# A change to a kernel

A Trainium2 kernel in Tile. Each change is traced through the code before it is run; then its result is given, and at the end why.

## The inputs

From the reference program:

~~~python
D_MODEL = 2048
BATCH = 1
SEQ = 256
DEPTH = 1
ATTN_HEADS = 8
HEAD_DIM = 128
ATTN_WIDTH = ATTN_HEADS * HEAD_DIM
CONV_WIDTH = D_MODEL // 2
CONV_K = 3
MOBA_BLOCK = 256
MOBA_TOP_K = 3
QUERY_CHUNK = 64
D_FF = 4 * D_MODEL
PLE_DIM = 256
RMS_EPS = 1e-6
IN_SIZES = (ATTN_WIDTH, ATTN_WIDTH, ATTN_WIDTH, CONV_WIDTH, CONV_WIDTH, CONV_WIDTH, D_MODEL, D_MODEL)
IN_COLS = sum(IN_SIZES)
kernel_name = 'hybrid_moba_shortconv_block'
_drawn_inputs = setup_inputs
def setup_inputs(seed: int = 0) -> dict:
    key = jax.random.key(seed)
    ks = jax.random.split(key, 16)
    f32 = jnp.float32
    def nrm(k, shape, scale):
        return jax.random.normal(k, shape, f32) * scale
    def gain(k, shape):
        return 1.0 + 0.05 * jax.random.normal(k, shape, f32)
    return {
        'x': nrm(ks[0], (BATCH, SEQ, D_MODEL), 1.0),
        'p': nrm(ks[1], (DEPTH, BATCH, SEQ, PLE_DIM), 1.0),
        'g_mix': gain(ks[2], (DEPTH, D_MODEL)),
        'w_in': nrm(ks[3], (DEPTH, D_MODEL, IN_COLS), D_MODEL ** -0.5),
        'g_q': gain(ks[4], (DEPTH, HEAD_DIM)),
        'g_k': gain(ks[5], (DEPTH, HEAD_DIM)),
        'w_conv': nrm(ks[6], (DEPTH, CONV_K, CONV_WIDTH), CONV_K ** -0.5),
        'w_attn_out': nrm(ks[7], (DEPTH, ATTN_WIDTH, D_MODEL), ATTN_WIDTH ** -0.5),
        'w_conv_out': nrm(ks[8], (DEPTH, CONV_WIDTH, D_MODEL), CONV_WIDTH ** -0.5),
        'w_o': nrm(ks[9], (DEPTH, D_MODEL, D_MODEL), D_MODEL ** -0.5),
        'g_mlp': gain(ks[10], (DEPTH, D_MODEL)),
        'w_up': nrm(ks[11], (DEPTH, D_MODEL, D_FF), D_MODEL ** -0.5),
        'w_down': nrm(ks[12], (DEPTH, D_FF, D_MODEL), D_FF ** -0.5),
        'g_ple': gain(ks[13], (DEPTH, D_MODEL)),
        'w_ple_gate': nrm(ks[14], (DEPTH, D_MODEL, D_MODEL), D_MODEL ** -0.5),
        'w_ple_proj': nrm(ks[15], (DEPTH, PLE_DIM, D_MODEL), PLE_DIM ** -0.5),
    }
def setup_inputs(seed=0):
    import zlib
    import numpy as np
    out = dict(_drawn_inputs(seed))
    spreads = {}
    factors = {'g_q': 8.0, 'g_k': 8.0, 'g_ple': 23.076}
    for name, (base, spread) in spreads.items():
        noise = np.random.default_rng([zlib.crc32(name.encode()), seed]).standard_normal(out[name].shape)
        drawn = base * np.exp(spread * noise) if base else spread * noise
        out[name] = __import__('jax').numpy.asarray(drawn.astype(out[name].dtype))
    for name, factor in factors.items():
        out[name] = (out[name] * factor).astype(out[name].dtype)
    return out
~~~

## The kernel

This version passes the check below.

~~~python
from contextlib import ExitStack
import concourse.bass as bass
import concourse.tile as tile
from concourse import mybir
from concourse.masks import make_causal_mask, make_identity
from concourse._compat import with_exitstack
F32 = mybir.dt.float32
F32R = mybir.dt.float32r
AF = mybir.ActivationFunctionType
ALU = mybir.AluOpType
AX = mybir.AxisListType
PSUM = bass.MemoryType.PSUM
N_SLOT = 50
P = 128
S = 256
D = 2048
NT = S // P
HEADS = 8
HD = 128
CW = 512
KU = 4
UNIT = 2048
HALF = UNIT // 2
EPS = 1e-6
SCALE = HD ** -0.5
MASKED = -3.0e38
G_MIX, G_MLP, G_PLE, G_Q, G_K, W_CONV = 0, 16, 32, 48, 49, 50
N_VEC = W_CONV + 24
@with_exitstack
def hybrid_block_kernel(ctx: ExitStack, tc: tile.TileContext, ins: dict, out: bass.AP):
    nc = tc.nc
    const = ctx.enter_context(tc.tile_pool(name="const", bufs=1))
    wp = ctx.enter_context(tc.tile_pool(name="wp", bufs=7))
    bp = ctx.enter_context(tc.tile_pool(name="bp", bufs=N_SLOT))
    sm = ctx.enter_context(tc.tile_pool(name="sm", bufs=2))
    pp = ctx.enter_context(tc.tile_pool(name="pp", bufs=1, space=PSUM))
    dram = ctx.enter_context(tc.tile_pool(name="dram", bufs=1, space=bass.MemoryType.DRAM))
    def slot(shape, dtype, name):
        return bp.tile(shape, dtype, tag="slot", name=name)
    banks = {"acc": [0, 1, 2, 3, 4, 5], "tr": [6, 7]}
    def psum(kind, shape, name):
        i = banks[kind].pop(0)
        banks[kind].append(i)
        return pp.tile(shape, F32, tag=f"b{i}", name=name)
    def bank(name):
        return psum("acc", [P, CW], name)
    ordered = [False]
    def inorder(ins):
        return tc.keep_in_program_order(ins) if ordered[0] else ins
    def act(*args, **kw):
        return inorder(nc.scalar.activation(*args, **kw))
    def mm(*args, **kw):
        return inorder(nc.tensor.matmul(*args, **kw))
    def load(*args):
        return inorder(nc.sync.dma_start(*args))
    class vec_ops:
        def __getattr__(self, name):
            return lambda *args, **kw: inorder(getattr(nc.vector, name)(*args, **kw))
    dve = vec_ops()
    vec = const.tile([P, N_VEC], F32, name="vec")
    nc.scalar.dma_start(vec, ins["vec"])
    half = const.tile([P, 8], F32, name="half")
    dve.memset(half, -0.5)
    warm = const.tile([P, 8], F32, name="warm")
    act(warm, half, AF.Copy)
    ident = const.tile([P, P], F32, name="ident")
    make_identity(nc, ident)
    ones = const.tile([P, P], F32, name="ones")
    nc.gpsimd.memset(ones, 1.0)
    mask = const.tile([P, 3, P], F32, name="mask")
    make_causal_mask(nc, mask[:, 0, :], MASKED)
    nc.gpsimd.memset(mask[:, 1, :], 0.0)
    make_causal_mask(nc, mask[:, 2, :], MASKED)
    def col(i):
        return vec[:, i:i + 1]
    def rsqrt_mean(dst, sumsq, n, k):
        dve.tensor_scalar(dst, sumsq, 1.0 / n, EPS, op0=ALU.mult, op1=ALU.add)
        nc.gpsimd.tensor_tensor(dst, dst, half[:, :k], op=ALU.pow)
    def split(hi, lo, src, gain=None):
        if gain is None:
            act(hi, src, AF.Copy)
            dve.tensor_sub(lo, src, hi.bitcast(F32))
        else:
            act(hi, src, AF.Copy, scale=gain)
            dve.scalar_tensor_tensor(lo, src, gain, hi.bitcast(F32), op0=ALU.mult, op1=ALU.subtract)
    def xsplit(xs, k, src, gain=None):
        x = slot([P, 2, S], F32R, "x")
        split(x[:, 0, :], x[:, 1, :], src, gain)
        xs[k] = x
    pending = []
    def run_pending(n):
        for _ in range(min(n, len(pending))):
            pending.pop(0)()
    def split_half(raw, step=HALF, between=None):
        hi = wp.tile([P, HALF], F32R, tag="hi", name="w_hi")
        lo = wp.tile([P, HALF], F32R, tag="lo", name="w_lo")
        for i in range(0, HALF, step):
            if between:
                between(i // step)
            split(hi[:, i:i + step], lo[:, i:i + step], raw[:, i:i + step])
        return hi, lo
    def load_unit(w):
        raw = wp.tile([P, UNIT], F32, tag="raw", name="raw", bufs=3)
        load(raw, w)
        return [split_half(raw[:, h * HALF:(h + 1) * HALF]) for h in range(2)]
    def load_half(w):
        raw = wp.tile([P, HALF], F32, tag="raw", name="raw", bufs=3)
        load(raw, w)
        return split_half(raw)
    def load_rows(w):
        raw = wp.tile([P, UNIT], F32, tag="raw", name="raw", bufs=3)
        load(raw.rearrange("p (n f) -> p n f", n=4), w.rearrange("n p f -> p n f"))
        src = raw.rearrange("p (n k m) -> p k n m", n=4, k=KU)
        halves = []
        for h in range(2):
            hi = wp.tile([P, HALF], F32R, tag="hi", name="w_hi")
            lo = wp.tile([P, HALF], F32R, tag="lo", name="w_lo")
            view = [t.rearrange("p (k n m) -> p k n m", n=4, k=2) for t in (hi, lo)]
            for j in range(2):
                split(view[0][:, j], view[1][:, j], src[:, 2 * h + j])
            halves.append((hi, lo))
        return halves
    def rows(units, xs, name, pops=1):
        nu = len(units)
        ps = [bank(f"ps_{name}_{t}") for t in range(NT)]
        for u, unit in enumerate(units):
            wt = unit()
            for j in range(KU):
                k = KU * u + j
                hi, lo = (p[:, (j % 2) * CW:(j % 2 + 1) * CW] for p in wt[j // 2])
                for t in range(NT):
                    xh, xl = (xs[k][:, i, t * P:(t + 1) * P] for i in range(2))
                    mm(ps[t], xh, hi, start=k == 0, stop=False)
                    mm(ps[t], xh, lo, start=False, stop=False)
                    mm(ps[t], xl, hi, start=False, stop=k == KU * nu - 1)
            run_pending(pops)
        return ps
    def qkv(c, loader=load_unit):
        return [lambda u=u: loader(ins["w_qkv"][c, u]) for u in range(4)]
    def tiles(wname, n, us=range(4)):
        w = ins[wname]
        return [lambda u=u: load_rows(w[n:n + 4, :, u * CW:(u + 1) * CW]) for u in us]
    def tile_of(wt, part, i):
        return wt[i // 8][part][:, (i % 8) * P:(i % 8 + 1) * P]
    def cols(wt, xs, name, at=0, nk=16, flush=None):
        ps = bank(f"ps_{name}")
        def high(k):
            mm(ps, tile_of(wt, 0, at + k), xs[k].rearrange("p a s -> p (a s)"), start=k == 0, stop=k == nk - 1)
        for k in range(nk - 1):
            if k == flush:
                run_pending(len(pending))
            high(k)
        for k in range(nk):
            mm(ps[:, S:], tile_of(wt, 1, at + k), xs[k][:, 0, :], start=False, stop=False)
        high(nk - 1)
        return ps
    def total(dst, ps):
        act(dst, ps[:, S:], AF.Copy)
        dve.tensor_add(dst, ps[:, :S], dst)
    def temp(name):
        return sm.tile([P, S], F32, tag="temp", name=name, bufs=8)
    def square_sum(ss, i, src):
        if i == 0:
            act(ss, src, AF.Square)
        else:
            sq = sm.tile([P, 2, S], F32, tag="sq", name="sq", bufs=1)
            act(sq, src, AF.Square)
            dve.tensor_add(ss, ss, sq)
    def rstd_columns(ss, name):
        ps = psum("tr", [P, NT], f"ps_ss_{name}")
        for t in range(NT):
            for i in range(2):
                mm(ps[:, t:t + 1], ss[:, i, t * P:(t + 1) * P], ones[:, 0:1], start=i == 0, stop=i == 1)
        rstd = const.tile([P, NT], F32, name=f"rstd_{name}")
        rsqrt_mean(rstd, ps, D, NT)
        return rstd
    def rstd_rows(rstd, name):
        diag = slot([P, NT, P], F32, f"diag_{name}")
        for t in range(NT):
            dve.tensor_scalar_mul(diag[:, t, :], ident, rstd[:, t:t + 1])
        ps = psum("tr", [P, S], f"ps_rstd_{name}")
        mm(ps, ones, diag.rearrange("p t s -> p (t s)"), start=True, stop=True)
        row = const.tile([P, S], F32, name=f"rstd_row_{name}")
        act(row, ps, AF.Copy)
        return row
    xT, st0, xraw = {}, {}, {}
    ss0 = slot([P, 2, S], F32, "ss0")
    def load_first(w):
        raw = wp.tile([P, UNIT], F32, tag="raw", name="raw", bufs=3)
        at = len(xraw)
        for i in range(KU):
            load(raw[:, i * CW:(i + 1) * CW], w[:, i * CW:(i + 1) * CW])
            if i % 2 == 0:
                u = at + i // 2
                xraw[u] = slot([P, 2, S], F32, f"x_{u}")
                src = ins["xT"][u].rearrange("p (k s) -> p k s", s=S)
                if u == 0:
                    for k in range(2):
                        load(xraw[u][:, k, :], src[:, k, :])
                else:
                    load(xraw[u], src)
        def split_x(k):
            xsplit(xT, k, xraw[k // 2][:, k % 2, :], col(G_MIX + k))
        return [split_half(raw[:, h * HALF:(h + 1) * HALF], CW, lambda i: split_x(2 * (at + h) + i)) for h in range(2)]
    def x_stats():
        for u in range(8):
            pending.append(lambda u=u: square_sum(ss0, u, xraw[u]))
        pending.append(lambda: st0.update(col=rstd_columns(ss0, "mix")))
        pending.append(lambda: st0.update(row=rstd_rows(st0["col"], "mix")))
    qs, ks, vs = {}, {}, {}
    def tokens(ps, name):
        parts = []
        for t in range(NT):
            raw = slot([P, CW], F32, f"{name}_{t}")
            act(raw, ps[t], AF.Copy, scale=st0["col"][:, t:t + 1])
            parts.append(raw)
        return parts
    def qk_evac(ps, name):
        parts = tokens(ps, name)
        ssq = sm.tile([P, NT, 4], F32, tag="ssqh", name=f"ssq_{name}")
        for t in range(NT):
            junk = sm.tile([P, HD], F32, tag="junk", name="junk", bufs=1)
            for h in range(4):
                act(junk, parts[t][:, h * HD:(h + 1) * HD], AF.Square, accum_out=ssq[:, t, h:h + 1])
        rinv = sm.tile([P, NT, 4, 1], F32, tag="rinvh", name=f"rinv_{name}")
        rsqrt_mean(rinv.rearrange("p t h o -> p (t h o)"), ssq.rearrange("p t h -> p (t h)"), HD, NT * 4)
        for t in range(NT):
            heads = parts[t].rearrange("p (h d) -> p h d", d=HD)
            dve.tensor_mul(heads, heads, rinv[:, t].to_broadcast([P, 4, HD]))
        return parts
    attnT = {}
    def head(h):
        c, o = h // 4, (h % 4) * HD
        st = {}
        def qk_transpose():
            ps = psum("tr", [P, 2, S], f"tr_qk_{h}")
            for i, src in enumerate((qs[c], ks[c])):
                for t in range(NT):
                    nc.tensor.transpose(ps[:, i, t * P:(t + 1) * P], src[t][:, o:o + HD], ident)
            qk = slot([P, 2, S], F32, f"qkT_{h}")
            for i, g in enumerate((G_Q, G_K)):
                act(qk[:, i, :], ps[:, i, :], AF.Copy, scale=col(g))
            st["qk"] = qk
        def scores():
            qk = st["qk"]
            ps = psum("tr", [P, 3, P], f"ps_s_{h}")
            mm(ps[:, 0, :], qk[:, 0, :P], qk[:, 1, :P], start=True, stop=True)
            mm(ps[:, 1:3, :], qk[:, 0, P:], qk[:, 1, :], start=True, stop=True)
            s = slot([P, 3, P], F32, f"s_{h}")
            dve.scalar_tensor_tensor(s, ps, SCALE, mask, op0=ALU.mult, op1=ALU.add)
            nmax = sm.tile([P, NT], F32, tag="nmax", name=f"nmax_{h}")
            den = sm.tile([P, NT], F32, tag="den", name=f"den_{h}")
            for t, part in enumerate((s[:, 0, :], s[:, 1:3, :].rearrange("p a b -> p (a b)"))):
                dve.tensor_reduce(nmax[:, t:t + 1], part, axis=AX.X, op=ALU.max, negate=True)
                act(part, part, AF.Exp, bias=nmax[:, t:t + 1], accum_out=den[:, t:t + 1])
            dve.reciprocal(den, den)
            dve.tensor_scalar_mul(s[:, 0, :], s[:, 0, :], den[:, 0:1])
            dve.tensor_scalar_mul(s[:, 1:3, :], s[:, 1:3, :], den[:, 1:2])
            st["p"] = s
        def p_transpose():
            ps = psum("tr", [P, 3, P], f"tr_p_{h}")
            for i in range(3):
                nc.tensor.transpose(ps[:, i, :], st["p"][:, i, :], ident)
            pT = slot([P, 3, P], F32, f"pT_{h}")
            act(pT, ps, AF.Copy)
            st["pT"] = pT
        def values():
            pT = st["pT"]
            ps = psum("tr", [P, S], f"ps_o_{h}")
            mm(ps, vs[c][0][:, o:o + HD], pT[:, 0:2, :], start=True, stop=False)
            mm(ps[:, P:], vs[c][1][:, o:o + HD], pT[:, 2, :], start=False, stop=True)
            xsplit(attnT, h, ps)
        pending.extend((qk_transpose, scores, p_transpose, values))
    for c in range(2):
        if c == 0:
            ps_q = rows(qkv(0, load_first), xT, "q0")
            x_stats()
            ps_k = rows(qkv(2), xT, "k0", pops=3)
            qs[c], ks[c] = qk_evac(ps_q, "q0"), qk_evac(ps_k, "k0")
        else:
            qs[c] = qk_evac(rows(qkv(1), xT, "q1"), "q1")
            ks[c] = qk_evac(rows(qkv(3), xT, "k1"), "k1")
        vs[c] = tokens(rows(qkv(4 + c), xT, f"v{c}"), f"v{c}")
        for h in range(4 * c, 4 * c + 4):
            head(h)
    w_in = ins["w_in"]
    row0 = st0["row"]
    convT = {}
    for j in range(8):
        cc, cx, cb = temp("cc"), temp("cx"), temp("cb")
        for i, dst in ((1, cc), (2, cx), (0, cb)):
            total(dst, cols(load_unit(w_in[8 * i + j]), xT, f"conv{i}_{j}"))
            dve.tensor_mul(dst, dst, row0)
            run_pending(1)
        u = sm.tile([P, S + 2], F32, tag="u", name=f"u_{j}")
        nc.gpsimd.memset(u[:, 0:2], 0.0)
        dve.tensor_mul(u[:, 2:], cc, cx)
        y = temp("y")
        act(y, u[:, 2:], AF.Copy, scale=col(W_CONV + 16 + j))
        dve.scalar_tensor_tensor(y, u[:, 1:S + 1], col(W_CONV + 8 + j), y, op0=ALU.mult, op1=ALU.add)
        dve.scalar_tensor_tensor(y, u[:, 0:S], col(W_CONV + j), y, op0=ALU.mult, op1=ALU.add)
        dve.tensor_mul(y, y, cb)
        xsplit(convT, j, y)
    def transposed(n, src, done):
        ps = psum("tr", [P, 2, S], f"tr_{n}")
        for i in range(2):
            o = (n + i) % 4 * P
            for t in range(NT):
                nc.tensor.transpose(ps[:, i, t * P:(t + 1) * P], src[t][:, o:o + P], ident)
        done(n, ps)
    mT = {}
    def split_m(n, ps):
        for i in range(2):
            xsplit(mT, n + i, ps[:, i, :])
    for c in range(4):
        gates = []
        for i in range(2):
            ps = rows(tiles("w_in", 24 + 16 * i + 4 * c), xT, f"g{i}_{c}", pops=2)
            g = [slot([P, CW], F32, f"g{i}_{c}_{t}") for t in range(NT)]
            for t in range(NT):
                act(g[t], ps[t], AF.Sigmoid, scale=st0["col"][:, t:t + 1])
            gates.append(g)
        run_pending(len(pending))
        for i, xs in enumerate((attnT, convT)):
            ps = rows(tiles("w_branch", 4 * c, range(2 * i, 2 * i + 2)), xs, f"y{i}_{c}")
            for t in range(NT):
                dve.tensor_mul(gates[i][t], ps[t], gates[i][t])
        for t in range(NT):
            dve.tensor_add(gates[0][t], gates[0][t], gates[1][t])
        for n in (4 * c, 4 * c + 2):
            pending.append(lambda n=n, m=gates[0]: transposed(n, m, split_m))
    r = {}
    def add_to_r(n, src):
        dst = r[n // 2][:, n % 2, :]
        for i in range(2):
            dve.tensor_add(dst, src[:, i * S:(i + 1) * S], dst)
    for u in range(8):
        r[u] = slot([P, 2, S], F32, f"r_{u}")
        load(r[u], ins["xT"][u].rearrange("p (k s) -> p k s", s=S))
    hT = {}
    ss1 = slot([P, 2, S], F32, "ss1")
    r_kept = [dram.tile([P, 2, S], F32, tag=f"r{u}", name=f"r_kept_{u}") for u in range(4)]
    for n in range(16):
        add_to_r(n, cols(load_unit(ins["w_o"][n]), mT, f"o_{n}", flush=12))
        xsplit(hT, n, r[n // 2][:, n % 2, :], col(G_MLP + n))
        if n % 2 == 1:
            square_sum(ss1, n // 2, r[n // 2])
            if n // 2 < 4:
                nc.gpsimd.dma_start(r_kept[n // 2], r[n // 2])
    hP = {}
    row1 = None
    ss2 = slot([P, 2, S], F32, "ss2")
    uT, u_raw, wS, sums, wU, evac = {}, {}, {}, {}, {}, {}
    banks["acc"], banks["tr"] = [4, 5, 6], [2, 3]
    prod = {}
    units = []
    for q in range(4):
        units += [("up", i) for i in range(16 * q + (q > 0), 16 * q + 16 + (q < 3))]
        units += [("dn", (q, n)) for n in range(8, 16)]
    up_at = {i: g for g, (kind, i) in enumerate(units) if kind == "up"}
    NU = len(units)
    todo = [(j, i) for j in range(32) for i in range(3)]
    after = []
    for g in range(NU):
        some = []
        while todo and len(some) < (1 if g < 88 else 2) and up_at[2 * todo[0][0] + 1] + 3 <= g:
            some.append(todo.pop(0))
        after.append(some)
    assert not todo
    def load_raw(g):
        if g < NU:
            kind, i = units[g]
            w = ins["w_up"][i] if kind == "up" else ins["w_down"][16 * i[0] + i[1]]
            wU[g] = [wp.tile([P, UNIT], F32, tag="raw", name="raw", bufs=3)]
            load(wU[g][0], w)
    def split_unit(g, h):
        if g < NU:
            raw = wU[g][0]
            wU[g].append(split_half(raw[:, h * HALF:(h + 1) * HALF]))
    def half_tiles(name):
        return tuple(wp.tile([P, HALF], F32R, tag=t, name=f"{name}_{t}") for t in ("hi", "lo"))
    def load_pair(j):
        q, k = j // 8, 2 * (j % 8)
        raw = wp.tile([P, 4, CW], F32, tag="raw", name="raw_s", bufs=3)
        for i, (n, d) in enumerate(((0, 0), (4, 1), (4, 0), (0, 1))):
            src = ins["w_down"][16 * q + n:16 * q + n + 4, :, (k + d) * P:(k + d + 1) * P]
            load(raw[:, i, :].rearrange("p (n m) -> p n m", n=4), src.rearrange("n p m -> p n m"))
        wS[j] = {"raw": raw}
    def both(w, names, hi, lo):
        for i, name in enumerate(names):
            w[name] = hi[:, i * CW:(i + 1) * CW], lo[:, i * CW:(i + 1) * CW]
    def split_part(j, i):
        w = wS[j]
        if i == 0:
            raw = w["raw"]
            hi, lo = half_tiles("b")
            flat = raw[:, 0:2, :].rearrange("p a f -> p (a f)")
            split(hi, lo, flat)
            both(w, ("B11", "B22"), hi, lo)
            sum_u(j)
            t = wp.tile([P, 2, CW], F32, tag="t", name="t13", bufs=2)
            dve.tensor_sub(t, raw[:, 0:2, :], raw[:, 2:3, :].to_broadcast([P, 2, CW]))
            w["t13"] = t
        elif i == 1:
            raw, t = w["raw"], w["t13"]
            hi, lo = half_tiles("t13")
            split(hi, lo, t.rearrange("p a f -> p (a f)"))
            both(w, ("T1", "T3"), hi, lo)
            t2 = wp.tile([P, 2, CW], F32, tag="t", name="t24", bufs=2)
            dve.tensor_add(t2[:, 0, :], raw[:, 1, :], t[:, 0, :])
            dve.tensor_sub(t2[:, 1, :], t2[:, 0, :], raw[:, 3, :])
            hi, lo = (slot([P, CW], F32R, f"b21_{n}") for n in range(2))
            split(hi, lo, raw[:, 3, :])
            w["B21"] = hi, lo
            w["t24"] = t2
        else:
            hi, lo = half_tiles("t24")
            split(hi, lo, w["t24"].rearrange("p a f -> p (a f)"))
            both(w, ("T2", "T4"), hi, lo)
    def sum_u(j):
        a11, a12, a21, a22 = (u_raw[2 * j + k][:, t * P:(t + 1) * P] for t in range(2) for k in range(2))
        s = slot([P, 4, P], F32, "s_raw")
        dve.tensor_add(s[:, 0, :], a21, a22)
        dve.tensor_sub(s[:, 1, :], s[:, 0, :], a11)
        dve.tensor_sub(s[:, 2, :], a11, a21)
        dve.tensor_sub(s[:, 3, :], a12, s[:, 1, :])
        hi, lo = (slot([P, 4, P], F32R, f"s_{i}") for i in range(2))
        split(hi, lo, s)
        for i in range(4):
            sums[j, f"S{i + 1}"] = hi[:, i, :], lo[:, i, :]
    PRODUCTS = ((("P1", "A11", "B11"), ("P3", "S4", "B22")), (("P5", "S1", "T1"), ("P7", "S3", "T3")),
                (("P2", "A12", "B21"), ("P6", "S2", "T2"), ("P4", "A22", "T4")))
    def pair_part(j, i):
        for name, a, b in PRODUCTS[i]:
            if j == 0:
                prod[name] = pp.tile([P, CW], F32, tag=f"b{int(name[1]) - 1}", name=name)
            if a[0] == "A":
                at = slice((int(a[1]) - 1) * P, int(a[1]) * P)
                xh, xl = (uT[2 * j + int(a[2]) - 1][:, h, at] for h in range(2))
            else:
                xh, xl = sums[j, a]
            wh, wl = wS[j][b]
            mm(prod[name], xh, wh, start=j == 0, stop=False)
            mm(prod[name], xh, wl, start=False, stop=False)
            mm(prod[name], xl, wh, start=False, stop=j == 31)
    def evacuated(ps, name):
        st = slot([P, CW], F32, name)
        act(st, ps, AF.Copy)
        return st
    def up_done(k, st):
        a = temp("a")
        dve.tensor_add(a, st[:, :S], st[:, S:])
        dve.scalar_tensor_tensor(a, a, 0.0, row1, op0=ALU.max, op1=ALU.mult)
        act(a, a, AF.Square)
        u_raw[k] = a
        xsplit(uT, k, a)
    def enter_ple(u):
        square_sum(ss2, len(hP), r[u])
        for i in range(2):
            xsplit(hP, 2 * u + i, r[u][:, i, :], col(G_PLE + 2 * u + i))
    def dn_done(q, n, st):
        if q < 3:
            for i in range(2):
                nc.gpsimd.dma_start(r[n // 2][:, n % 2, :], st[:, i * S:(i + 1) * S], accum_op=ALU.add)
        else:
            add_to_r(n, st)
            if n % 2 == 1:
                enter_ple(n // 2)
    def end_r(n, ps):
        u = n // 2
        dve.tensor_add(r[u], ps, r[u])
        enter_ple(u)
    def end_products():
        p1 = evacuated(prod["P1"], "p1")
        u2, c11, u3, c12, c21, c22 = (slot([P, CW], F32, n) for n in ("u2", "c11", "u3", "c12", "c21", "c22"))
        dve.tensor_add(u2, prod["P6"], p1)
        dve.tensor_add(c11, prod["P2"], p1)
        dve.tensor_add(u3, prod["P7"], u2)
        dve.tensor_sub(c21, u3, prod["P4"])
        dve.tensor_sub(c12, u2, prod["P5"])
        dve.tensor_sub(c22, u3, prod["P5"])
        dve.tensor_add(c12, c12, prod["P3"])
        banks["acc"], banks["tr"] = [7, 1, 5], [0, 6]
        for n, m in ((0, (c11, c21)), (2, (c11, c21)), (4, (c12, c22)), (6, (c12, c22))):
            pending.append(lambda n=n, m=m: transposed(n, m, end_r))
    for g in range(2):
        load_raw(g)
        for h in range(2):
            split_unit(g, h)
    load_raw(2)
    ended = False
    for g in range(NU):
        kind, i = units[g]
        ordered[0] = g > 1
        if g == 3:
            banks["acc"] = [7]
        load_raw(g + 3)
        for j, part in after[min(g + 3, NU - 1)]:
            if part == 0 and j not in wS:
                load_pair(j)
        if kind == "up":
            ps = cols(wU[g][1:], hT, f"up_{i}")
        else:
            ps = cols(wU[g][1:], {k: uT[16 * i[0] + k] for k in range(16)}, f"dn_{i[0]}_{i[1]}")
        if g == 0:
            rstd1 = rstd_columns(ss1, "mlp")
        if g == 1:
            row1 = rstd_rows(rstd1, "mlp")
        split_unit(g + 2, 0)
        for n in range(g) if g > 1 else ():
            if n in evac:
                k, m = units[n]
                up_done(m, evac.pop(n)) if k == "up" else dn_done(*m, evac.pop(n))
        if g + 1 < NU:
            for j, part in after[g + 1]:
                split_part(j, part)
        split_unit(g + 2, 1)
        evac[g] = evacuated(ps, kind)
        if kind == "up" and i == 63:
            up_done(i, evac.pop(g))
        for j, part in after[g]:
            pair_part(j, part)
        if not ended and prod and all(not a for a in after[g + 1:]):
            ended = True
            end_products()
            for u in range(4):
                r[u] = slot([P, 2, S], F32, f"r_{u}")
                nc.gpsimd.dma_start(r[u], r_kept[u])
        run_pending(1)
    ordered[0] = False
    dn_done(3, 15, evac.pop(NU - 1))
    run_pending(len(pending))
    banks["acc"], banks["tr"] = [1, 2, 3, 4, 5, 7], [0, 6]
    praw = slot([P, 2, S], F32, "p")
    load(praw, ins["pT"].rearrange("p (k s) -> p k s", s=S))
    pT = {}
    for k in range(2):
        xsplit(pT, k, praw[:, k, :])
    def finish(n, gate, proj):
        y = temp(f"o_{n}")
        total(y, gate)
        dve.tensor_mul(y, y, row2)
        act(y, y, AF.Sigmoid)
        if n < 15:
            z = temp(f"proj_{n}")
            total(z, proj)
        else:
            z = proj[:, :S]
        dve.tensor_mul(y, z, y)
        dve.tensor_add(y, y, r[n // 2][:, n % 2, :])
        load(out[n * P:(n + 1) * P, :], y)
    ready = []
    for n in range(16):
        wt = load_unit(ins["w_ple_gate"][n])
        if n % 4 == 0:
            wproj = load_half(ins["w_ple_proj"][n // 4])
        gate = cols(wt, hP, f"pg_{n}", flush=12)
        if n < 15:
            proj = cols([wproj], pT, f"proj_{n}", at=2 * (n % 4), nk=2)
        else:
            proj = bank("ps_proj_15")
            for k in range(2):
                wh, wl = (p[:, (6 + k) * P:(7 + k) * P] for p in wproj)
                xh, xl = (pT[k][:, i, :] for i in range(2))
                mm(proj[:, :S], wh, xh, start=k == 0, stop=False)
                mm(proj[:, :S], wh, xl, start=False, stop=False)
                mm(proj[:, :S], wl, xh, start=False, stop=k == 1)
        ready.append((n, gate, proj))
        if n == 0:
            rstd2 = rstd_columns(ss2, "ple")
            continue
        if n == 1:
            row2 = rstd_rows(rstd2, "ple")
        for args in ready:
            finish(*args)
        ready = []
def _chunks(w):
    import numpy as _np
    k, n = w.shape
    w = w.reshape(k // (KU * P), KU, P, n // CW, CW).transpose(3, 0, 2, 1, 4)
    return _np.ascontiguousarray(w).reshape(n // CW, k // (KU * P), P, UNIT)
def _tiles(w):
    import numpy as _np
    k, n = w.shape
    w = w.reshape(k // D, 16, P, n // P, P).transpose(0, 3, 2, 1, 4)
    return _np.ascontiguousarray(w).reshape(-1, P, UNIT)
def kernel(**inputs):
    import numpy as _np
    import concourse.bacc as _bacc
    from concourse.bass_utils import run_bass_kernel_spmd as _run
    a = {k: _np.asarray(v) for k, v in inputs.items()}
    def pairs(v):
        t = v.T.reshape(-1, 2, P, S).transpose(0, 2, 1, 3)
        return _np.ascontiguousarray(t).reshape(-1, P, 2 * S)
    lay = {"xT": pairs(a["x"][0]), "pT": pairs(a["p"][0, 0])[0]}
    rows = [a[k][0].reshape(-1, P) for k in ("g_mix", "g_mlp", "g_ple", "g_q", "g_k", "w_conv")]
    lay["vec"] = _np.ascontiguousarray(_np.concatenate(rows, axis=0).T)
    w_in = a["w_in"][0]
    lay["w_qkv"] = _chunks(w_in[:, :3 * HEADS * HD])
    lay["w_in"] = _tiles(w_in[:, 3 * HEADS * HD:])
    lay["w_branch"] = _tiles(_np.concatenate([a["w_attn_out"][0], a["w_conv_out"][0]], axis=0))
    for k in ("w_o", "w_up", "w_down", "w_ple_gate"):
        lay[k] = _tiles(a[k][0])
    w = a["w_ple_proj"][0].reshape(2, P, 4, 4, P).transpose(2, 1, 3, 0, 4)
    lay["w_ple_proj"] = _np.ascontiguousarray(w).reshape(4, P, HALF)
    nc = _bacc.Bacc("TRN2", target_bir_lowering=False, num_devices=1)
    ins = {
        k: nc.dram_tensor(f"in_{k}_dram", v.shape, mybir.dt.from_np(v.dtype), kind="ExternalInput").ap()
        for k, v in lay.items()
    }
    out = nc.dram_tensor("out_dram", (D, S), F32, kind="ExternalOutput").ap()
    with tile.TileContext(nc) as tc:
        hybrid_block_kernel(tc, ins, out)
    r = _run(nc, [{f"in_{k}_dram": v for k, v in lay.items()}], core_ids=[0])
    return _np.ascontiguousarray(r.results[0]["out_dram"].T).reshape(1, S, D)
~~~

## The check

Each version is built for the chip and then run in the instruction-level simulator with its race detector on. The run must end, and the outputs must be finite and agree with the reference within bounds. A version can fail by a data race, a semaphore race, a deadlock, NaN or inf, wrong values, a read of memory that it has not written, or a refusal by the build. The simulator fills memory that was never written with NaN and refuses most reads of bytes that still belong to an earlier tile. Tile gives a tile its slot at its first write; tiles of one tag take their slots in the order in which the code first writes them, while other ready work may be reordered; a deadlock over slots is found when the kernel is built.

## Change 1, to the kernel above

~~~diff
--- before.py
+++ after.py
@@ -10,7 +10,7 @@
 ALU = mybir.AluOpType
 AX = mybir.AxisListType
 PSUM = bass.MemoryType.PSUM
-N_SLOT = 50
+N_SLOT = 45
 P = 128
 S = 256
 D = 2048
@@ -76,6 +76,10 @@
     def rsqrt_mean(dst, sumsq, n, k):
         dve.tensor_scalar(dst, sumsq, 1.0 / n, EPS, op0=ALU.mult, op1=ALU.add)
         nc.gpsimd.tensor_tensor(dst, dst, half[:, :k], op=ALU.pow)
+    def high(hi, src):
+        act(hi, src, AF.Copy)
+    def low(lo, src, hi):
+        dve.tensor_sub(lo, src, hi.bitcast(F32))
     def split(hi, lo, src, gain=None):
         if gain is None:
             act(hi, src, AF.Copy)
@@ -83,8 +87,8 @@
         else:
             act(hi, src, AF.Copy, scale=gain)
             dve.scalar_tensor_tensor(lo, src, gain, hi.bitcast(F32), op0=ALU.mult, op1=ALU.subtract)
-    def xsplit(xs, k, src, gain=None):
-        x = slot([P, 2, S], F32R, "x")
+    def xsplit(xs, k, src, gain=None, room=None):
+        x = slot([P, 2, S], F32R, "x") if room is None else room
         split(x[:, 0, :], x[:, 1, :], src, gain)
         xs[k] = x
     pending = []
@@ -100,15 +104,15 @@
             split(hi[:, i:i + step], lo[:, i:i + step], raw[:, i:i + step])
         return hi, lo
     def load_unit(w):
-        raw = wp.tile([P, UNIT], F32, tag="raw", name="raw", bufs=3)
+        raw = wp.tile([P, UNIT], F32, tag="raw", name="raw", bufs=4)
         load(raw, w)
         return [split_half(raw[:, h * HALF:(h + 1) * HALF]) for h in range(2)]
     def load_half(w):
-        raw = wp.tile([P, HALF], F32, tag="raw", name="raw", bufs=3)
+        raw = wp.tile([P, HALF], F32, tag="raw", name="raw", bufs=4)
         load(raw, w)
         return split_half(raw)
     def load_rows(w):
-        raw = wp.tile([P, UNIT], F32, tag="raw", name="raw", bufs=3)
+        raw = wp.tile([P, UNIT], F32, tag="raw", name="raw", bufs=4)
         load(raw.rearrange("p (n f) -> p n f", n=4), w.rearrange("n p f -> p n f"))
         src = raw.rearrange("p (n k m) -> p k n m", n=4, k=KU)
         halves = []
@@ -158,7 +162,7 @@
         act(dst, ps[:, S:], AF.Copy)
         dve.tensor_add(dst, ps[:, :S], dst)
     def temp(name):
-        return sm.tile([P, S], F32, tag="temp", name=name, bufs=8)
+        return sm.tile([P, S], F32, tag="temp", name=name, bufs=10)
     def square_sum(ss, i, src):
         if i == 0:
             act(ss, src, AF.Square)
@@ -186,7 +190,7 @@
     xT, st0, xraw = {}, {}, {}
     ss0 = slot([P, 2, S], F32, "ss0")
     def load_first(w):
-        raw = wp.tile([P, UNIT], F32, tag="raw", name="raw", bufs=3)
+        raw = wp.tile([P, UNIT], F32, tag="raw", name="raw", bufs=4)
         at = len(xraw)
         for i in range(KU):
             load(raw[:, i * CW:(i + 1) * CW], w[:, i * CW:(i + 1) * CW])
@@ -310,8 +314,9 @@
         done(n, ps)
     mT = {}
     def split_m(n, ps):
+        room = wp.tile([P, 2, 2, S], F32R, tag="t", name="x_m", bufs=2) if n < 4 else None
         for i in range(2):
-            xsplit(mT, n + i, ps[:, i, :])
+            xsplit(mT, n + i, ps[:, i, :], room=None if room is None else room[:, i])
     for c in range(4):
         gates = []
         for i in range(2):
@@ -339,14 +344,13 @@
         load(r[u], ins["xT"][u].rearrange("p (k s) -> p k s", s=S))
     hT = {}
     ss1 = slot([P, 2, S], F32, "ss1")
-    r_kept = [dram.tile([P, 2, S], F32, tag=f"r{u}", name=f"r_kept_{u}") for u in range(4)]
+    r_kept = [dram.tile([P, 2, S], F32, tag=f"r{u}", name=f"r_kept_{u}") for u in range(8)]
     for n in range(16):
         add_to_r(n, cols(load_unit(ins["w_o"][n]), mT, f"o_{n}", flush=12))
         xsplit(hT, n, r[n // 2][:, n % 2, :], col(G_MLP + n))
         if n % 2 == 1:
             square_sum(ss1, n // 2, r[n // 2])
-            if n // 2 < 4:
-                nc.gpsimd.dma_start(r_kept[n // 2], r[n // 2])
+            nc.gpsimd.dma_start(r_kept[n // 2], r[n // 2])
     hP = {}
     row1 = None
     ss2 = slot([P, 2, S], F32, "ss2")
@@ -359,64 +363,40 @@
         units += [("dn", (q, n)) for n in range(8, 16)]
     up_at = {i: g for g, (kind, i) in enumerate(units) if kind == "up"}
     NU = len(units)
-    todo = [(j, i) for j in range(32) for i in range(3)]
-    after = []
-    for g in range(NU):
+    todo = [(j, x) for j in range(32) for x in range(4)]
+    staged = []
+    for g in range(NU + 1):
+        kind = units[min(g, NU - 1)][0]
+        quota = (2 if g >= 72 and g % 2 == 0 else 1) if kind == "up" else 3 if g >= 88 or g % 4 == 0 else 2
         some = []
-        while todo and len(some) < (1 if g < 88 else 2) and up_at[2 * todo[0][0] + 1] + 3 <= g:
+        while todo and len(some) < quota and up_at[2 * todo[0][0] + 1] + 3 <= g:
             some.append(todo.pop(0))
-        after.append(some)
+        staged.append(some)
     assert not todo
+    def stages(g):
+        return staged[g] if 0 <= g < len(staged) else ()
     def load_raw(g):
         if g < NU:
             kind, i = units[g]
             w = ins["w_up"][i] if kind == "up" else ins["w_down"][16 * i[0] + i[1]]
-            wU[g] = [wp.tile([P, UNIT], F32, tag="raw", name="raw", bufs=3)]
+            wU[g] = [wp.tile([P, UNIT], F32, tag="raw", name="raw", bufs=4)]
             load(wU[g][0], w)
-    def split_unit(g, h):
-        if g < NU:
-            raw = wU[g][0]
-            wU[g].append(split_half(raw[:, h * HALF:(h + 1) * HALF]))
     def half_tiles(name):
         return tuple(wp.tile([P, HALF], F32R, tag=t, name=f"{name}_{t}") for t in ("hi", "lo"))
+    def unit_half(g, h):
+        if g >= NU:
+            return (lambda: None,) * 2
+        raw = wU[g][0][:, h * HALF:(h + 1) * HALF]
+        hi, lo = half_tiles("w")
+        wU[g].append((hi, lo))
+        return lambda: high(hi, raw), lambda: low(lo, raw, hi)
     def load_pair(j):
         q, k = j // 8, 2 * (j % 8)
-        raw = wp.tile([P, 4, CW], F32, tag="raw", name="raw_s", bufs=3)
+        raw = wp.tile([P, 4, CW], F32, tag="raw", name="raw_s", bufs=4)
         for i, (n, d) in enumerate(((0, 0), (4, 1), (4, 0), (0, 1))):
             src = ins["w_down"][16 * q + n:16 * q + n + 4, :, (k + d) * P:(k + d + 1) * P]
             load(raw[:, i, :].rearrange("p (n m) -> p n m", n=4), src.rearrange("n p m -> p n m"))
         wS[j] = {"raw": raw}
-    def both(w, names, hi, lo):
-        for i, name in enumerate(names):
-            w[name] = hi[:, i * CW:(i + 1) * CW], lo[:, i * CW:(i + 1) * CW]
-    def split_part(j, i):
-        w = wS[j]
-        if i == 0:
-            raw = w["raw"]
-            hi, lo = half_tiles("b")
-            flat = raw[:, 0:2, :].rearrange("p a f -> p (a f)")
-            split(hi, lo, flat)
-            both(w, ("B11", "B22"), hi, lo)
-            sum_u(j)
-            t = wp.tile([P, 2, CW], F32, tag="t", name="t13", bufs=2)
-            dve.tensor_sub(t, raw[:, 0:2, :], raw[:, 2:3, :].to_broadcast([P, 2, CW]))
-            w["t13"] = t
-        elif i == 1:
-            raw, t = w["raw"], w["t13"]
-            hi, lo = half_tiles("t13")
-            split(hi, lo, t.rearrange("p a f -> p (a f)"))
-            both(w, ("T1", "T3"), hi, lo)
-            t2 = wp.tile([P, 2, CW], F32, tag="t", name="t24", bufs=2)
-            dve.tensor_add(t2[:, 0, :], raw[:, 1, :], t[:, 0, :])
-            dve.tensor_sub(t2[:, 1, :], t2[:, 0, :], raw[:, 3, :])
-            hi, lo = (slot([P, CW], F32R, f"b21_{n}") for n in range(2))
-            split(hi, lo, raw[:, 3, :])
-            w["B21"] = hi, lo
-            w["t24"] = t2
-        else:
-            hi, lo = half_tiles("t24")
-            split(hi, lo, w["t24"].rearrange("p a f -> p (a f)"))
-            both(w, ("T2", "T4"), hi, lo)
     def sum_u(j):
         a11, a12, a21, a22 = (u_raw[2 * j + k][:, t * P:(t + 1) * P] for t in range(2) for k in range(2))
         s = slot([P, 4, P], F32, "s_raw")
@@ -424,21 +404,58 @@
         dve.tensor_sub(s[:, 1, :], s[:, 0, :], a11)
         dve.tensor_sub(s[:, 2, :], a11, a21)
         dve.tensor_sub(s[:, 3, :], a12, s[:, 1, :])
-        hi, lo = (slot([P, 4, P], F32R, f"s_{i}") for i in range(2))
-        split(hi, lo, s)
-        for i in range(4):
-            sums[j, f"S{i + 1}"] = hi[:, i, :], lo[:, i, :]
+        sums[j] = s
+    def keep(w, names, hi, lo):
+        for i, name in enumerate(names):
+            w[name] = hi[:, i * CW:(i + 1) * CW], lo[:, i * CW:(i + 1) * CW]
+    def stage(j, x):
+        w = wS[j]
+        def pieces(hi, lo, src):
+            return [(True, lambda: high(hi, src)), (False, lambda: low(lo, src, hi))]
+        if x == 0:
+            if j not in sums:
+                sum_u(j)
+            hi, lo = half_tiles("b")
+            keep(w, ("B11", "B22"), hi, lo)
+            s = sums.pop(j)
+            sh, sl = (slot([P, 4, P], F32R, f"s_{i}") for i in range(2))
+            for i in range(4):
+                w[f"S{i + 1}"] = sh[:, i, :], sl[:, i, :]
+            return pieces(hi, lo, w["raw"][:, 0:2, :].rearrange("p a f -> p (a f)")) + pieces(sh, sl, s)
+        if x == 1:
+            raw = w["raw"]
+            t = w["t13"] = wp.tile([P, 2, CW], F32, tag="t", name="t13", bufs=2)
+            hi, lo = half_tiles("t13")
+            keep(w, ("T1", "T3"), hi, lo)
+            first = [(False, lambda: dve.tensor_sub(t, raw[:, 0:2, :], raw[:, 2:3, :].to_broadcast([P, 2, CW])))]
+            return first + pieces(hi, lo, t.rearrange("p a f -> p (a f)"))
+        if x == 2:
+            raw, t13 = w["raw"], w["t13"]
+            t = w["t24"] = wp.tile([P, 2, CW], F32, tag="t", name="t24", bufs=2)
+            hi, lo = (slot([P, CW], F32R, f"b21_{n}") for n in range(2))
+            w["B21"] = hi, lo
+            part = pieces(hi, lo, raw[:, 3, :])
+            return part[:1] + [
+                (False, lambda: dve.tensor_add(t[:, 0, :], raw[:, 1, :], t13[:, 0, :])),
+                (False, lambda: dve.tensor_sub(t[:, 1, :], t[:, 0, :], raw[:, 3, :])),
+            ] + part[1:]
+        hi, lo = half_tiles("t24")
+        keep(w, ("T2", "T4"), hi, lo)
+        part = pieces(hi, lo, w["t24"].rearrange("p a f -> p (a f)"))
+        if j + 1 < 32 and 2 * j + 3 in u_raw:
+            part.insert(1, (False, lambda: sum_u(j + 1)))
+        return part
     PRODUCTS = ((("P1", "A11", "B11"), ("P3", "S4", "B22")), (("P5", "S1", "T1"), ("P7", "S3", "T3")),
-                (("P2", "A12", "B21"), ("P6", "S2", "T2"), ("P4", "A22", "T4")))
-    def pair_part(j, i):
-        for name, a, b in PRODUCTS[i]:
+                (("P2", "A12", "B21"),), (("P6", "S2", "T2"), ("P4", "A22", "T4")))
+    def products(j, x):
+        for name, a, b in PRODUCTS[x]:
             if j == 0:
                 prod[name] = pp.tile([P, CW], F32, tag=f"b{int(name[1]) - 1}", name=name)
             if a[0] == "A":
                 at = slice((int(a[1]) - 1) * P, int(a[1]) * P)
                 xh, xl = (uT[2 * j + int(a[2]) - 1][:, h, at] for h in range(2))
             else:
-                xh, xl = sums[j, a]
+                xh, xl = wS[j][a]
             wh, wl = wS[j][b]
             mm(prod[name], xh, wh, start=j == 0, stop=False)
             mm(prod[name], xh, wl, start=False, stop=False)
@@ -447,13 +464,16 @@
         st = slot([P, CW], F32, name)
         act(st, ps, AF.Copy)
         return st
-    def up_done(k, st):
-        a = temp("a")
+    def up_sum(k, st):
+        a = u_raw[k] = temp("a")
         dve.tensor_add(a, st[:, :S], st[:, S:])
         dve.scalar_tensor_tensor(a, a, 0.0, row1, op0=ALU.max, op1=ALU.mult)
-        act(a, a, AF.Square)
-        u_raw[k] = a
-        xsplit(uT, k, a)
+    def up_high(k):
+        act(u_raw[k], u_raw[k], AF.Square)
+        uT[k] = slot([P, 2, S], F32R, "x")
+        high(uT[k][:, 0, :], u_raw[k])
+    def up_low(k):
+        low(uT[k][:, 1, :], u_raw[k], uT[k][:, 0, :])
     def enter_ple(u):
         square_sum(ss2, len(hP), r[u])
         for i in range(2):
@@ -461,7 +481,7 @@
     def dn_done(q, n, st):
         if q < 3:
             for i in range(2):
-                nc.gpsimd.dma_start(r[n // 2][:, n % 2, :], st[:, i * S:(i + 1) * S], accum_op=ALU.add)
+                nc.gpsimd.dma_start(r_kept[n // 2][:, n % 2, :], st[:, i * S:(i + 1) * S], accum_op=ALU.add)
         else:
             add_to_r(n, st)
             if n % 2 == 1:
@@ -486,7 +506,8 @@
     for g in range(2):
         load_raw(g)
         for h in range(2):
-            split_unit(g, h)
+            for work in unit_half(g, h):
+                work()
     load_raw(2)
     ended = False
     for g in range(NU):
@@ -495,37 +516,49 @@
         if g == 3:
             banks["acc"] = [7]
         load_raw(g + 3)
-        for j, part in after[min(g + 3, NU - 1)]:
-            if part == 0 and j not in wS:
+        for j, x in stages(g + 2):
+            if x == 0:
                 load_pair(j)
-        if kind == "up":
-            ps = cols(wU[g][1:], hT, f"up_{i}")
-        else:
-            ps = cols(wU[g][1:], {k: uT[16 * i[0] + k] for k in range(16)}, f"dn_{i[0]}_{i[1]}")
+        if g == 85:
+            for u in range(8):
+                r[u] = slot([P, 2, S], F32, f"r_{u}")
+                nc.gpsimd.dma_start(r[u], r_kept[u])
+        xs = hT if kind == "up" else {k: uT[16 * i[0] + k] for k in range(16)}
+        ps = cols(wU[g][1:], xs, f"{kind}_{g}")
         if g == 0:
             rstd1 = rstd_columns(ss1, "mlp")
         if g == 1:
             row1 = rstd_rows(rstd1, "mlp")
-        split_unit(g + 2, 0)
-        for n in range(g) if g > 1 else ():
-            if n in evac:
-                k, m = units[n]
-                up_done(m, evac.pop(n)) if k == "up" else dn_done(*m, evac.pop(n))
-        if g + 1 < NU:
-            for j, part in after[g + 1]:
-                split_part(j, part)
-        split_unit(g + 2, 1)
+        done = [n for n in range(g) if n in evac] if g > 1 else []
+        ups = [units[n][1] for n in done if units[n][0] == "up"]
+        on_act, on_dve = unit_half(g + 2, 0)
+        on_act()
+        for n in done:
+            if units[n][0] == "up":
+                up_sum(units[n][1], evac.pop(n))
+        on_dve()
+        for k in ups:
+            up_high(k)
+        for k in ups:
+            up_low(k)
+        for n in done:
+            if units[n][0] == "dn":
+                dn_done(*units[n][1], evac.pop(n))
+        for j, x in stages(g):
+            for _, work in stage(j, x):
+                work()
+        for work in unit_half(g + 2, 1):
+            work()
         evac[g] = evacuated(ps, kind)
         if kind == "up" and i == 63:
-            up_done(i, evac.pop(g))
-        for j, part in after[g]:
-            pair_part(j, part)
-        if not ended and prod and all(not a for a in after[g + 1:]):
+            up_sum(i, evac.pop(g))
+            up_high(i)
+            up_low(i)
+        for j, x in stages(g - 1):
+            products(j, x)
+        if not ended and prod and not any(staged[g:]):
             ended = True
             end_products()
-            for u in range(4):
-                r[u] = slot([P, 2, S], F32, f"r_{u}")
-                nc.gpsimd.dma_start(r[u], r_kept[u])
         run_pending(1)
     ordered[0] = False
     dn_done(3, 15, evac.pop(NU - 1))
~~~

### Trace

1. Hunks in order.
 - `N_SLOT` goes from 50 to 45 (tag "slot", 2048 bytes each).
 - `high`/`low` are added, and `xsplit` gains `room`.
 - Tag "raw" goes from 3 to 4 buffers, tag "temp" from 8 to 10.
 - `split_m` puts mT[0..3] in two [P,2,2,S] tiles of tag "t".
 - `r_kept` grows to 8 DRAM tiles, all written in the w_o loop.
 - `after` becomes `staged`, with four stages per pair j.
 - `split_unit`, `split_part` and `pair_part` become `unit_half`, `stage` and `products`; S parts move from `sums` to `wS[j]`.
 - `up_done` splits into `up_sum`, `up_high`, `up_low`.
 - `dn_done` for q<3 accumulates into `r_kept`; `r` is reloaded at g == 85.
 - The end test becomes `not any(staged[g:])`.

2. SBUF bytes per partition. hi and lo are 7·4096 each, 57344. raw 4·8192 = 32768. t 2·4096 = 8192. slot 45·2048 = 92160. temp 10·1024 = 10240. sq 2048, junk 512, u 2·1032, small statistics about 160. const about 6016. Sum near 211500, against about 208 KiB, so within 5 KiB. The delta is exact: +8192 +2048 −10240 = 0. `x_m` is 2·2·256·4 = 4096 bytes, equal to `t13`, so tag "t" keeps its size. The footprint equals that of the version that builds.

3. Slots in the mixer. At c=3: xT 16, attnT 8, convT 8, mT[4..11] 8, gates 4: 44 of 45. The c=2 sums are released by `run_pending` in the first unit of g0_3, before those gates are written. `r_0` can take slot 45; `r_1` waits for xT, whose last readers are the g1_3 matmuls. Nothing there needs r. In the w_o loop: mT 12, r 8, hT 16, ss1: 37. Attention peaks near 35. No cycle.

4. Tag "t" lifetime. `x_m` tiles for n=0 and 2 fill both buffers until o_15. The next "t" write is `t13` at stage x=1, first at g=5, after every w_o matmul in PE order. `room[:, i]` is [P,2,S], contiguous, and `xs[k].rearrange("p a s -> p (a s)")` works on it. mT[0..3] are written before `cols` reads them.

5. Unit positions: up 0..16 at g 0..16, dn 17..24, up 17..32 at 25..40, dn 41..48, up 33..48 at 49..64, dn 65..72, up 49..63 at 73..87, dn 88..95. NU = 96. Stage index 4j+x: g=4..16 takes 0..12, g=17..24 takes 13..30, g=25 takes 31. j=8 waits for 25+3 = 28. The same shape repeats to index 95 at g=73. Then g=76 takes 96,97, and so on, g=86 takes 111,112, g=87 113, g=88 114–116, g=89 117–119, g=90 120–122, g=91 123–125, g=92 126,127. The assert holds.

6. Does `products` find everything? It runs `stages(g - 1)`, one iteration after `stage`. B11/B22 and S1..S4 are set at x=0, T1/T3 at x=1, B21 at x=2, T2/T4 at x=3; PRODUCTS has four rows to match. `sums.pop(j)` at x=0 is preceded by `if j not in sums: sum_u(j)`. At g=25, index 31, `2*j+3` = 17 is not in `u_raw`, so `sum_u(8)` is left to g=28, where up 17 was summed at g=26. The last product, j=31 x=3, is at g=93. `staged[93:]` is empty, so `end_products` follows it in that same iteration, after stop at j == 31.

7. Temps: can u_raw exceed 10? At g=15, u14 joins u6..u13: 9. `sum_u(3)` at index 11 frees two. u16 at g=17 makes 9 again. `sum_u(4)` comes at g=18. The second quarter gives u22..u30 = 9 at g=39, and 9 at g=41. The last quarter stays lower because its quota is larger. It fits.

8. hi/lo with 7 buffers. In iteration g, PE work is `cols(g)` and products of g−1, needing no ACT work of g. What must coexist is wU[g+1] 2, wU[g+2] 2 and tiles of stages(g). g=91 has x=3,0,1: 3 tiles, total 7. g=20 (19,20,21) likewise 7. Exactly enough, and ACT order matches tile order: half 0, stages, half 1.

9. Raw with 4 buffers. In the one-per-g rhythm: wU[g+2], wU[g+3], pair j, pair j+1: 4. At g=88: j28 (x=2 at 88), j29, wU[90], wU[91], and load of j30: a fifth. That load waits for the release by splitting wU[90] or stage 114, both on ACT/DVE and depending only on loads already queued earlier. g=89 repeats it with j31 and frees j29 at index 118. The result is a stall rather than a cycle, since nothing those operations need sits behind SP's blocked load.

10. Slots in the MLP. dn phases: hT 16, uT 17, sh/sl 4, s_raw 1, evac 2 to 3: about 41. At g=86: hT 16, uT48..61 14, r 8, sh/sl of j27 2, s_raw 1, sh/sl of j28 2: 43; once s_raw is gone, evac takes one. At g=87 hT is freed by `cols(87)`, which needs only the bank evacuated in 86, so uT62 and uT63 find room. At g=93: uT 16, r 8, ss2 1, hP 4, evac 1, end tiles 7: 37. At g=95 about 40. Below 45 throughout.

11. r's DRAM path. Each `r_kept[u]` is written whole, then receives `accum_op=ALU.add` from gpsimd. The Trainium skill's DMA page warns that an accumulate beside another access of the same bytes loses data unless the earlier DMA's semaphore is waited for, and that a queue gives no order. Here both sides are tracked tiles, so the two adds for i=0,1, and write-before-add, are read/write conflicts on one DRAM tile for which Tile inserts the waits. Gpsimd is the legal issuer. The last q=2 unit is done at g=73; the reload at 85 reads after it. `add_to_r` for q=3 starts at g=89. r[0..3] get `end_r` after the reload.

12. up 63: `up_sum`, `up_high`, `up_low` run at g=87, before dn at 88. up 15 is done at g=16, before dn at 17. `up_low` reads `u_raw` after the Square; `sum_u` follows in the stages.

13. PSUM: P tiles take b0..b6 from g=5; `cols` uses bank 7 from g=3; g=0..2 used 4,5,6 and rstd 2,3. After `end_products`, banks 1, 5, 0, 6 wait for their product readers. No two live tiles share a bank. Closures: `pieces` binds its arguments, and the local `high(k)` in `cols` shadows only there.

14. Weighing: the tightest spots are hi/lo at exactly 7, slots at 44, and the fifth raw load. The riskiest new access is the accumulate into `r_kept[n // 2][:, n % 2, :]`, closed by its being a tracked DRAM tile whose reload `nc.gpsimd.dma_start(r[u], r_kept[u])` comes later in the code. No fault was found; a pass is expected.

Verdict before the run: it passes the check (chance of passing: 84 in 100).

### Result

The version passed the check. It also gave the right result on a Trainium2 chip.

## Why change 1 passed

A near version deadlocked:

~~~text
DeadlockException: Deadlock detected!
Tile a_6467 (needed by I-6468, InstTensorTensor from kernel.py::58) is waiting for a slot of tag 'temp' of pool 'sm' (bufs=8); all of that tag's slots are held by a_5936, a_6001, a_6069, a_6138, a_6203, a_6267, a_6333, a_6402.
Tile raw_s_6495 (needed by I-6496, InstDMACopy from kernel.py::55) is waiting for a slot of tag 'raw' of pool 'wp' (bufs=4); all of that tag's slots are held by raw_6359, raw_6429, raw_6493, raw_s_6361.
Tile ps_up_16_6500 (needed by I-6501, InstMatmult from kernel.py::53) is waiting for a slot of tag 'b7' of pool 'pp' (bufs=1); all of that tag's slots are held by ps_up_15_6431.
[cut]
~~~

From that version to this one:

~~~diff
--- before.py
+++ after.py
@@ -11,5 +11,5 @@
 AX = mybir.AxisListType
 PSUM = bass.MemoryType.PSUM
-N_SLOT = 46
+N_SLOT = 45
 P = 128
 S = 256
@@ -163,5 +163,5 @@
         dve.tensor_add(dst, ps[:, :S], dst)
     def temp(name):
-        return sm.tile([P, S], F32, tag="temp", name=name, bufs=8)
+        return sm.tile([P, S], F32, tag="temp", name=name, bufs=10)
     def square_sum(ss, i, src):
         if i == 0:
~~~

The closest break is tag "temp". Rule, from the message and the stated slot order: a write needing a slot blocks forever if every holder's release lies behind it in kept program order.

`up_sum` allocates `a` and keeps it in `u_raw` until `sum_u` reads it. With g > 1, `inorder` fixes the order of the calls it wraps on each engine. Stage index 7 at g=11 runs `sum_u(2)`, so after it u6 is the oldest kept. `sum_u(3)` is in index 11 at g=15, but `up_sum(14)` comes earlier in that iteration. It makes u6..u14 nine live tiles.

`bufs=10` holds them. The near version had `bufs=8`, and its message shows `a_6467` waiting with eight `a` tiles held. The number 6467 lies between `ps_up_15_6431` and `ps_up_16_6500`, so the tile belongs to g=15: it is u14, against u6..u13. The blocked `InstTensorTensor` matches the add in `up_sum`. The waits of `raw_s_6495` and `ps_up_16_6500` likely follow: the vector and scalar work that would release raw and evacuate `ps_up_15_6431` stands behind it.

Nine recurs at g=17, 39, 41, 63 and 65. `N_SLOT = 45` pays for the two temps: 46·2048 + 8·1024 and 45·2048 + 10·1024 are both 102400 bytes. The older order summed a pair inside its part 0 only, on another schedule, and ran with eight.

The trace in hindsight. The forecast was right. Step 7 decided it: "u14 joins u6..u13: 9", with `sum_u(3)` at index 11 only afterwards, recounts correctly, as do g=17, 39 and 41; it leaves out the third quarter, which also reaches nine at g=63 and 65.

Step 10 is false in "43" and "Below 45 throughout". It omits the `b21_{n}` pair written by stage index 110 at g=85 and read by `products` at the end of g=86. The worst case is 16+14+8+2+1+2+2 = 45, all slots. It drains because the tensor engine reaches those products without the scalar work of g=86. The same pair is missing from "about 41" for the dn phases, which can reach about 43, and step 14's "slots at 44" is low by one.

Step 11 is false in saying that each `r_kept[u]` receives the accumulate: the dn units have n = 8..15, so only `r_kept[4]` to `r_kept[7]` do.

Steps 2, 5, 8 and 9 recount correctly. The pass settles the hi/lo count of 7, the fifth raw load and the slot doubt for this build; the chip run supports the DRAM accumulate path.

To carry over. When a change moves the last reader of a rotating tile later in an iteration, or keeps program order around it, count the live tiles at each new write before that iteration's release, and compare the maximum with `bufs`.
